# Two-layer modulated block: forgetting attention, gated convolution and squared-ReLU MLPs

A Trainium2 kernel in raw Bass, and a series of changes to it. Each change is traced through the code, then its result is given.

The kernel runs 256 tokens of width 2048 through a forgetting-attention layer, a gated short-convolution layer, a squared-ReLU MLP after each, and a final norm. Work is cut into units of 512 output columns. Each unit streams its weights in eight pairs that the scalar engine rounds to a high part, the vector engine reduces to a low remainder, and the tensor engine multiplies into PSUM banks 0 to 3. Hooks in the eight slots of a unit interleave other work: the modulation vectors accumulated in `acc`, norm transposes in banks 4 to 7, attention, and residual adds through `scratch`. Every engine runs its own program, and counting semaphores such as `split_used`, `hi_ready`, `stat_step` and `mod_ready` order one engine against another and one instruction against a later one on the same engine.

## The inputs

The reference program's inputs, by name, type and shape:

~~~text
x: float32 [1, 256, 2048]
c: float32 [1, 2048]
ada_w: float32 [2, 2048, 12288]
ada_b: float32 [2, 12288]
norm_mix: float32 [2, 2048]
norm_mlp: float32 [2, 2048]
fox_w_in: float32 [1, 2048, 6160]
fox_b_f: float32 [1, 16]
fox_w_out: float32 [1, 2048, 2048]
conv_w_in: float32 [1, 2048, 6144]
conv_w: float32 [1, 3, 2048]
conv_w_out: float32 [1, 2048, 2048]
mlp_w_up: float32 [2, 2048, 8192]
mlp_w_down: float32 [2, 8192, 2048]
final_norm: float32 [2048]
~~~

## The kernel

This version passes the check below. Parts that the changes do not touch are left out, as marked.

~~~python
from contextlib import ExitStack
import concourse.bass as bass
from concourse import mybir
F32 = mybir.dt.float32
F32R = mybir.dt.float32r
ACT = mybir.ActivationFunctionType
ALU = mybir.AluOpType
AX = mybir.AxisListType
P = 128
D = 2048
T = 256
H = 16
DH = D // H
FF = 4 * D
NMOD = 6
EPS = 1e-6
SCALE = float(DH) ** -0.5
MASKED = -1.0e30
KC = D // P
TT = T // P
NU = 512
NB = NU // P
NG = D // NU
QK = 4
NQ = KC // QK
EK = 2
NE = KC // EK
WR = 4
SLICES = FF // D
VROWS = 96
U_QKV = 0
U_OUT0 = U_QKV + 3 * NG
U_MLP0 = U_OUT0 + NG
U_CONV = U_MLP0 + 2 * NG * SLICES
# ... lines 35 to 37 left out
PARTS = [(0, 0), (0, 1), (0, 2), (0, 3), (0, 4), (0, 5), (1, 0), (1, 1), (1, 3), (1, 2), (1, 4), (1, 5)]
SH_MIX0, SC_MIX0, _, SH_MLP0, SC_MLP0, _, SH_MIX1, SC_MIX1, SH_MLP1, _, SC_MLP1, _ = range(12)
GATE = {(0, 2): 0, (0, 5): 1, (1, 2): 2, (1, 5): 3}
A_START = 2 * NG
ADA = ([(b, n) for n in range(NG) for b in (SC_MIX0, SH_MIX0)]
       + [(b, n) for b in (3, 4, 2, 5, 6, 7, 8, 9, 10, 11) for n in range(NG)])
A_MLP0 = A_START + 3 * NG
A_CONV = A_MLP0 + 4 * NG
A_MLP1 = A_CONV + 2 * NG
A_END = A_MLP1 + NG
RING = 6
START_DVE = 3
DENSE = [2] * 8
LIGHT = [1] * 8
MOST = [2, 2, 2, 2, 2, 2, 1, 1]
HALF = [2, 1, 2, 1, 2, 1, 2, 1]
NONE = [0] * 8
def plan(counts):
    first, done, ends = [], 0, []
    for per_slot in counts:
        row = []
        for s in per_slot:
            row.append((done, done + s))
            done += s
            while len(ends) < done // KC:
                ends.append(len(first) * NE + len(row) - 1)
        first.append(row)
    return first, ends
PLAN_QKV = plan([NONE] + [DENSE, LIGHT] + [DENSE, DENSE, LIGHT] * 3 + [MOST, MOST, MOST, [2, 2, 2, 0, 0, 0, 0, 0]])
PLAN_SLICE = plan([NONE, HALF, HALF, HALF, HALF, LIGHT, LIGHT, NONE])
PLAN_CONV = plan([NONE, DENSE, [1] * 7 + [0]] + [MOST, MOST, [1] * 7 + [0]] * 3)
def build(nc, x, c, ada_w, ada_b, norm_mix, norm_mlp, fox_w_in, fox_b_f, fox_w_out,
          conv_w_in, conv_w, conv_w_out, mlp_w_up, mlp_w_down, final_norm, out):
    ctx = ExitStack()
    with ctx:
        def sb(name, shape, dt=F32):
            return ctx.enter_context(nc.sbuf_tensor(name, shape, dt))
        def sem(name):
            return ctx.enter_context(nc.semaphore(name))
        def over(tensors):
            with ExitStack() as shared:
                return [shared.enter_context(nc.sbuf_tensor(*t)) for t in tensors]
# ... lines 80 to 135 left out
        nf_dram = nc.dram_tensor("nf_dram", (2, H, T), F32, kind="Internal").ap()
        ps = ctx.enter_context(nc.psum_tensor("ps", [P, 8, NU], F32))
        SUM = 7
        MIX_GAIN = [vcol[:, 0, KC * (1 + l):KC * (2 + l)] for l in range(2)]
        MLP_GAIN = [vcol[:, 0, KC * (3 + l):KC * (4 + l)] for l in range(2)]
# ... lines 141 to 202 left out
        block0_done = sem("block0_done")
        gated0 = sem("gated0")
        added0 = sem("added0")
        added = sem("added")
        relu = sem("relu")
        relu2 = sem("relu2")
        hid_hi = sem("hid_hi")
        hid_ready = sem("hid_ready")
        conv_zero = sem("conv_zero")
        conv_copied = sem("conv_copied")
        conv_in = sem("conv_in")
        conv_tap = sem("conv_tap")
        conv_step = sem("conv_step")
        conv_gated = sem("conv_gated")
        conv_hi = sem("conv_hi")
        conv_ready = sem("conv_ready")
# ... lines 219 to 222 left out
        def ds(start, size):
            return bass.ds(start, size)
        class Unit:
            def __init__(self, u, par, before):
                self.u, self.par, self.before = u, par, before
            def chan(self):
                return ps[:, 2 * self.par:2 * self.par + 2, :].rearrange("p b (j t) -> p (b j) t", t=T)
            def tok(self):
                return ps[:, 2 * self.par:2 * self.par + 2, :]
        def at(u):
            return Unit(u, u % 2, u // 2)
        def at_mlp(base, s, n):
            return Unit(base + 2 * NG * s + n, n % 2, base // 2 + NG * s + n // 2)
        def quarter(w, row0, q, col, width=NU):
            return w.rearrange("(k p) n -> p k n", p=P)[:, ds(row0 + QK * q, QK), ds(col, width)]
        def ada_quarter(i, q):
            b, n = ADA[i]
            layer, part = PARTS[b]
            return quarter(ada_w[layer], 0, q, D * part + NU * n)
        def cols(n):
            return slice(NU * n, NU * (n + 1))
        def sums_of(plan_, overrides={}):
            at_sum, at_store = {}, {}
            for i, end in enumerate(plan_[1]):
                s, t = overrides.get(i, (end + 2, end + 3))
                at_sum[s] = i
                at_store[t] = i
            return at_sum, at_store
        QKV_SUM, QKV_STORE = sums_of(PLAN_QKV, {2 * NG: (8 * 3 * NG + 5, 8 * 3 * NG + 6), 3 * NG - 1: (123, 123)})
        SLICE_SUM, SLICE_STORE = sums_of(PLAN_SLICE)
        CONV_SUM, CONV_STORE = sums_of(PLAN_CONV)
        @block.sync
        def _(sp):
            sp.dma_start(vrow[0:KC, 0, :], c.rearrange("b (k p) -> (b k) p", p=P)).then_inc(c_arrived, 16)
            def unit(u, w, row0, col, qs_=range(NQ), first=False):
                for q in qs_:
                    if not first:
# ... lines 260 to 292 left out
        def _(pool):
            pool.memset(ident[:, :], 0.0).then_inc(const_ready, 1)
            pool.memset(ident_r[:, :].bitcast(F32), 0.0).then_inc(const_ready, 1)
            pool.memset(causal[:, :].bitcast(F32), 0.0).then_inc(const_ready, 1)
# ... lines 297 to 319 left out
        def _(pe):
# ... lines 321 to 345 left out
            def pairs(un, src, multiply=chan_pair, ready=None, after=None, es=range(NE)):
                for e in es:
                    if e == 0 and not (isinstance(un.u, int) and un.u < 2):
                        pe.wait_ge(evacuated[un.par], un.before)
                    pe.wait_ge(split_ready, NE * un.u + e + 1)
                    if ready is not None:
                        ready(e)
                    multiply(un, e, src).then_inc(split_used, 1)
                    if after is not None and e in after:
                        after[e]()
            def by_block(un, src, ready=None, after=None):
                pairs(un, src, tok_pair, ready=ready, after=after, es=range(NE // 2))
                for e in range(NE // 2, NE):
# ... lines 359 to 363 left out
                for e in range(NE // 2, NE):
                    tok_pair(un, e, src, [1]).then_inc(split_used, 1)
            def ada_sum(i, slot, is_gate):
                pe.wait_ge(ada_steps, KC * (i - A_START + 1))
                pe.wait_ge(mod_ready, i)
                if is_gate:
                    last = mm(ps[:, SUM, :], ones[:, :], acc[:, slot, :], start=True, stop=True)
# ... lines 371 to 374 left out
                last.then_inc(ada_summed, 1)
            def sums(table, first, n, is_gate, extra=None):
                hooks = {}
                for e in range(NE):
                    calls = []
                    if NE * n + e in table:
                        i = table[NE * n + e]
                        calls.append(lambda i=i: ada_sum(first + i, i % 2, is_gate(i)))
                    if extra is not None and e in extra:
                        calls.append(extra[e])
                    if calls:
                        hooks[e] = lambda calls=calls: [f() for f in calls]
                return hooks
            pe.wait_ge(const_ready, 11)
            pe.wait_ge(c_arrived, 16)
            turn(ps[:, 4, 0:KC], vrow[0:KC, 0, :], ident[0:KC, 0:KC]).then_inc(c_turned, 1)
            pe.wait_ge(c_step, 5)
            def start_tile(i, q):
                t = NQ * i + q
                if q == 0 and i >= 2:
                    pe.wait_ge(mod_ready, i - 1)
                pe.wait_ge(start_arrived[t % RING], 16 * (t // RING + 1))
                for k in range(QK * q + START_DVE, QK * (q + 1)):
                    for j in range(NB):
                        last = mm(ps[:, 6 + i % 2, j:j + 1], start_ring[:, t % RING, k % QK, P * j:P * (j + 1)],
                                  ca[:, k:k + 1], start=(k == START_DVE and j == 0), stop=False, skip_group_check=True)
                last.then_inc(start_used, 1)
# ... lines 402 to 413 left out
            def turn_x(m):
# ... lines 415 to 422 left out
                last.then_inc(x_turned, 1)
            def h_chunks(i):
                return lambda e: pe.wait_ge(h_ready, NE * i + e + 1)
            first = at(0)
# ... lines 427 to 497 left out
            def qkv_gate(i):
                return i >= 2 * NG
# ... lines 500 to 508 left out
            def mid_chunks(sem_, n):
                return lambda e: e % 2 or pe.wait_ge(sem_, n + e // 2 + 1)
            for n in range(NG):
                hooks = sums(QKV_SUM, A_START, U_OUT0 + n, qkv_gate, None if n else {2: lambda: mix_values(NG - 1)})
# ... lines 513 to 516 left out
            def turn_pair(i, e, blocks=range(TT)):
                for a in blocks:
                    pe.wait_ge((scaled0, scaled1)[a], NQ * (i - 1) + e // 2 + 1)
                    for j in range(EK):
                        last = turn(ps[:, 4 + 2 * (e % 2) + j, P * a:P * (a + 1)],
                                    scratch[:, (e // 2) % 2, a, P * (EK * (e % 2) + j):P * (EK * (e % 2) + j + 1)], ident[:, :])
                if 1 in blocks:
                    last.then_inc(h_turned, 1)
            def norm(i):
                pe.wait_ge(mod_ready, (0, A_MLP0, A_CONV, A_MLP1)[i])
                turn_pair(i, 0, [0])
                turn_pair(i, 1, [0])
                turn_pair(i, 0, [1])
                turn_pair(i, 1, [1])
            def next_pair(i):
                return {e: (lambda e=e: turn_pair(i, e + 2)) for e in range(NE - 2)}
            def mlp_slice(base, s, l, first_ada=None, is_gate=False, norm_i=None):
                for n in range(2 * NG):
                    un = at_mlp(base, s, n)
                    extra = next_pair(norm_i) if norm_i is not None and n == 0 else None
                    hooks = extra if first_ada is None else sums(SLICE_SUM, first_ada, n, lambda i: is_gate, extra)
                    if n < NG:
                        pairs(un, h, ready=h_chunks(norm_i) if norm_i is not None and n == 0 else None, after=hooks)
                        continue
                    ready = mid_chunks(hid_ready, NG * SLICES * l + NG * s) if n == NG else None
                    if n == 2 * NG - 1:
                        by_block(un, mid, after=hooks)
                    else:
                        pairs(un, mid, tok_pair, ready=ready, after=hooks)
# ... lines 546 to 566 left out
        def _(act):
            op = nc.scalar.activation
            def split(u, i):
                e = (WR + i) % NE
                if e % 2 == 0:
                    act.wait_ge(raw_arrived[e // 2], 16 * (u + 1 + (WR + i) // NE))
                act.wait_ge(split_used, NE * u + i + 1)
                op(w_hi[:, e % WR], raw[:, e // 2, EK * (e % 2):EK * (e % 2 + 1)], ACT.Copy).then_inc(hi_ready, 1)
            def split_first(e):
                if e % 2 == 0:
                    act.wait_ge(raw_arrived[e // 2], 16)
                if e >= WR:
                    act.wait_ge(split_used, e - WR + 1)
                op(w_hi[:, e % WR], raw[:, e // 2, EK * (e % 2):EK * (e % 2 + 1)], ACT.Copy).then_inc(hi_ready, 1)
            def body(un, first=None, after=None, last=False):
                for i in range(NE):
                    if first is not None and i in first:
                        first[i]()
                    if i < WR or not last:
                        split(un.u, i)
                    if after is not None and i in after:
                        after[i]()
            def done(un):
                act.wait_ge(split_used, NE * un.u + NE)
# ... lines 591 to 603 left out
            act.dma_start(wf[:, :, :], fox_w_in[0].rearrange("(k p) n -> p k n", p=P)[:, :, 3 * D:3 * D + H]).then_inc(wf_arrived, 16)
            act.wait_ge(c_step, 1)
            op(ce[:, 0, :], c_col[:, :], ACT.Exp, scale=-1.0).then_inc(c_exp, 1)
            def square(i, n, a):
                count = i * TT * NG + TT * n + a
                if count:
                    act.wait_ge(squared, count)
                op(hb[:, a, :, :].rearrange("p k t -> p (k t)"), xr[:, a, cols(n)], ACT.Square,
                   accum_out=ss[:, a, n:n + 1]).then_inc(squared, 1)
            def take_root(i, a):
                act.wait_ge(stat_step, 3 if i == 0 else 10 * i + 4 * a)
                op(root[:, a:a + 1] if i else root[:, :], recip[:, a:a + 1] if i else recip[:, :], ACT.Sqrt
                   ).then_inc(root_ready, 1)
            act.wait_ge(x_arrived, 16)
            for n in range(NG):
                for a in range(TT):
                    square(0, n, a)
# ... lines 621 to 623 left out
            def scale_x(m):
# ... lines 625 to 627 left out
                for a in range(TT):
                    op(scratch[:, m % 2, a, :], xr[:, a, cols(m)], ACT.Copy, scale=inv[:, a:a + 1]).then_inc(x_scaled, 1)
            def copy_x(m):
                act.wait_ge(x_turned, m + 1)
                op(xnT[:, NB * m:NB * (m + 1), :],
                   ps[:, 2 + 2 * (m % 2):4 + 2 * (m % 2), :].rearrange("p b (j t) -> p (b j) t", t=T),
                   ACT.Copy).then_inc(x_copied, 1)
            scale_x(0)
            scale_x(1)
# ... lines 637 to 642 left out
            act.wait_ge(wf_arrived, 16)
            op(wf_hi[:, :, :], wf[:, :, :], ACT.Copy).then_inc(wf_split, 1)
            def high(i, e):
                act.wait_ge(mod_even, NE * i + e + 1)
                op(h[:, EK * e:EK * (e + 1), 0, :], hb[:, e % 2, :, :], ACT.Copy).then_inc(h_hi, 1)
            def start_pair(e):
                act.wait_ge(gain_ready, e // 2 + 1)
                act.wait_ge(mod_ready, 2 * (e // 2) + 2)
                act.wait_ge(x_copied, e // 2 + 1)
                if e >= 2:
# ... lines 653 to 667 left out
            def forget_half():
                act.wait_ge(f_done, 1)
                op(f_half, ps[0:H, 4, T:2 * T], ACT.Copy).then_inc(f_act, 1)
# ... lines 671 to 675 left out
            def forget_rows():
                act.wait_ge(f_done, 3)
                op(nf_hi[:, :], ps[0:H, 6, 0:T], ACT.Copy, scale=-1.0).then_inc(f_act, 1)
# ... lines 679 to 697 left out
            def round_probs(g):
                act.wait_ge(turned, g + 1)
                op(pa_hi, ps[:, 4:6, :].rearrange("p b (j t) -> p (b j) t", t=T), ACT.Copy).then_inc(pt_hi_ready, 1)
                op(pb_hi, ps[:, 6, :].rearrange("p (j t) -> p j t", t=P), ACT.Copy).then_inc(pt_hi_ready, 1)
# ... lines 702 to 705 left out
            def round_qkv(u):
# ... lines 707 to 709 left out
                if t == 2:
                    op(vs[:, :, 0, :], un.tok(), ACT.Copy).then_inc(qkv_hi, 1)
                else:
                    act.wait_ge(pv_done, g)
                    op((qs, ks)[t][:, :, 0, :], un.chan(), ACT.Copy, scale=SCALE if t == 0 else 1.0).then_inc(qkv_hi, 1)
            for u in range(3 * NG):
                g, t = u // 3, u % 3
# ... lines 717 to 735 left out
            def square_after(i, r0, n, a):
                act.wait_ge(added, r0 + n + 1)
                square(i, n, a)
            def residual(un, n, r0, norm_i=None, after=None, last=False):
                hooks = dict(after or {})
                if norm_i is not None and n:
                    hooks[2] = lambda: [square_after(norm_i, r0, n - 1, a) for a in range(TT)]
                if n < NG - 1:
                    body(un, None, hooks)
                    return
                for i in range(WR):
                    split(un.u, i)
                    if i in hooks:
                        hooks[i]()
                if norm_i is not None:
                    act.wait_ge(added0, r0 // NG + 1)
                    square(norm_i, n, 0)
                if not last:
                    split(un.u, 4)
                if norm_i is not None:
                    take_root(norm_i, 0)
                if norm_i is not None and not last:
                    scale0(norm_i, 0)
                    scale0(norm_i, 1)
                if not last:
                    split(un.u, 5)
                if norm_i is not None:
                    act.wait_ge(added, r0 + NG)
                    square(norm_i, n, 1)
                    take_root(norm_i, 1)
                if last:
                    return
                split(un.u, 6)
                if norm_i is not None:
                    norm_pair(norm_i, 0)
                split(un.u, 7)
                if norm_i is not None:
                    norm_pair(norm_i, 1)
                    scale0(norm_i, 2)
                    norm_pair(norm_i, 2)
            def scale0(i, m):
                act.wait_ge(inv_ready, TT * i + 1)
                if m >= 2:
                    act.wait_ge(h_turned, NE * (i - 1) + 2 * m - 2)
                op(scratch[:, m % 2, 0, :], xr[:, 0, cols(m)], ACT.Copy, scale=inv[:, 0:1]).then_inc(scaled0, 1)
            def norm_pair(i, e):
                shift = (0, SH_MLP0, SH_MIX1, SH_MLP1)[i]
# ... lines 783 to 793 left out
            def rest_of_norm(i):
                return {0: lambda: [norm_pair(i, 3), scale0(i, 3)], 1: lambda: norm_pair(i, 4), 2: lambda: norm_pair(i, 5),
                        3: lambda: norm_pair(i, 6), 4: lambda: norm_pair(i, 7)}
            def load_gate(layer, part, n_added):
                act.wait_ge(added, n_added)
                act.dma_start(gate[:, :], ada_b[layer:layer + 1, D * part:D * (part + 1)].broadcast_to([P, D])
                              ).then_inc(gate_arrived, 16)
            def first_gate():
                round_attn(NG - 1)
                act.dma_start(gate[:, :], ada_b[0:1, 2 * D:3 * D].broadcast_to([P, D])).then_inc(gate_arrived, 16)
            for n in range(NG):
                residual(at(U_OUT0 + n), n, R_OUT0, 1,
                         None if n else {0: lambda: round_probs(NG - 1), 3: first_gate})
            def hidden(un, n, hid, n_added):
                half = scratch[:, n % 2, :, :]
                flat_half = half.rearrange("p a n -> p (a n)").rearrange("p (j t) -> p j t", j=NB)
                done(un)
                act.wait_ge(added, n_added)
                if n >= 2:
                    act.wait_ge(hid_ready, hid - 1)
                op(flat_half, un.chan(), ACT.Relu).then_inc(evacuated[un.par], 1)
                act.wait_ge(evacuated[un.par], un.before + 1)
                op(half, half, ACT.Square).then_inc(relu2, 1)
                act.wait_ge(relu2, hid + 1)
                op(mid[:, NB * n:NB * (n + 1), 0, :], flat_half, ACT.Copy).then_inc(hid_hi, 1)
            def mlp_slice(base, s, l, norm_before=None, gate_part=None, norm_after=None, last=False):
                hid = SLICES * NG * l + NG * s
                r0 = (R_MLP0, R_MLP1)[l] + NG * s
                for n in range(NG):
                    un = at_mlp(base, s, n)
                    hooks = {7: lambda: hidden(un, n, hid + n, r0)}
                    if n == 0 and norm_before is not None:
                        hooks.update(rest_of_norm(norm_before))
                        hooks[5] = lambda: load_gate(l, gate_part, r0)
                    body(un, None, hooks)
                for n in range(NG):
                    final = None
                    if last and n == 0:
                        final = {0: load_final}
                    residual(at_mlp(base, s, NG + n), n, r0, norm_after, final, last=last and n == NG - 1)
            def load_final():
                act.dma_start(final_row[:, :], final_norm.rearrange("(o n) -> o n", o=1).broadcast_to([P, D])
                              ).then_inc(final_arrived, 16)
            mlp_slice(U_MLP0, 0, 0, norm_before=1, gate_part=5)
            with act.Fori(1, SLICES - 1) as s:
                mlp_slice(U_MLP0, s, 0)
            mlp_slice(U_MLP0, SLICES - 1, 0, norm_after=2)
            def conv_copy(i):
# ... lines 842 to 844 left out
                act.wait_ge(conv_ready, g)
                op((conv_b, conv_c)[t][:, :, :], un.chan(), ACT.Copy).then_inc(evacuated[un.par], 1)
            def conv_first_tap(g):
                act.wait_ge(conv_in, g + 1)
# ... lines 849 to 852 left out
            def conv_round(g):
                act.wait_ge(conv_gated, g + 1)
                op(mid[:, NB * g:NB * (g + 1), 0, :], conv_y, ACT.Copy).then_inc(conv_hi, 1)
            for i in range(3 * NG):
                g, t = i // 3, i % 3
# ... lines 858 to 871 left out
            for a in range(TT):
                act.wait_ge(inv_ready, TT * 4 + a + 1)
                act.wait_ge(final_step, NG - 1 + a + 1)
                op(y[:, a, D // 2:D], y[:, a, D // 2:D], ACT.Copy, scale=inv[:, a:a + 1]).then_inc(y_ready_act[a], 1)
                act.wait_ge(y_ready_act[a], 1)
                act.dma_start(out[0].rearrange("(a p) n -> p a n", p=P)[:, a, D // 2:D], y[:, a, D // 2:D]).then_inc(out_written, 16)
        @block.vector
        def _(dve):
            v = nc.vector
            def split(u, i):
                e = (WR + i) % NE
                dve.wait_ge(hi_ready, NE * u + WR + i + 1)
                v.tensor_tensor(w_lo[:, e % WR], raw[:, e // 2, EK * (e % 2):EK * (e % 2 + 1)],
                                w_hi[:, e % WR].bitcast(F32), ALU.subtract).then_inc(split_ready, 1)
            def split_first(e):
                split(-1, WR + e)
            def ada_step(k, slot, src, col, steps, count):
                if k == 0:
                    v.tensor_scalar(acc[:, slot, :], src, ca[:, col:col + 1], None, ALU.mult).then_inc(steps, 1)
                else:
                    dve.wait_ge(steps, count)
                    v.scalar_tensor_tensor(acc[:, slot, :], src, ca[:, col:col + 1], acc[:, slot, :],
                                           ALU.mult, ALU.add).then_inc(steps, 1)
            def ada(i0, steps):
                for step in range(*steps):
                    i, k = step // KC, step % KC
                    if k == 0 and (not isinstance(i0, int) or i0 + i > A_START):
                        dve.wait_ge(ada_summed, i0 + i - A_START - 1)
                    q = k // QK
                    if k % QK == 0:
                        dve.wait_ge(ada_arrived[q % 2], 16 * (2 * (i0 + i - A_START) + q // 2 + 1))
                    ada_step(k, i % 2, ada_raw[:, q % 2, k % QK, :], k, ada_steps, KC * (i0 + i - A_START) + k)
            def store_columns(i, col, bank, summed):
                dve.wait_ge(*summed)
                v.tensor_tensor(mod[:, ds(col, NB)], ps[:, bank, 0:NB], bias_of(col), ALU.add).then_inc(mod_ready, 1)
            def bias_of(col):
                return ada_bias[:, ds(col, NB)]
            def ada_store(i, col):
                store_columns(i, col, SUM, (ada_summed, i - A_START + 1))
            def gate_store(i, n, n_gate):
                dve.wait_ge(ada_summed, i - A_START + 1)
                dve.wait_ge(gate_arrived, 16 * n_gate)
                v.tensor_tensor(gate[:, cols(n)], ps[:, SUM, :], gate[:, cols(n)], ALU.add).then_inc(mod_ready, 1)
            def body(un, first=None, after=None, steps=None, i0=0, last=False):
                for i in range(NE):
                    if first is not None and i in first:
                        first[i]()
                    if i < WR or not last:
                        split(un.u, i)
                    if after is not None and i in after:
                        after[i]()
                    if steps is not None:
                        ada(i0, steps[i])
            def done(un):
                dve.wait_ge(split_used, NE * un.u + NE)
            stats = [0]
            def stat(instruction):
                instruction.then_inc(stat_step, 1)
                stats[0] += 1
                dve.wait_ge(stat_step, stats[0])
            def inverse_rms(a, calls):
                stat(v.reciprocal(recip[:, a], ms[:, a]))
# ... lines 934 to 942 left out
            dve.wait_ge(c_turned, 1)
            v.tensor_copy(c_col[:, :], ps[:, 4, 0:KC]).then_inc(c_step, 1)
            dve.wait_ge(c_exp, 1)
            v.tensor_scalar(ce[:, 1, :], ce[:, 0, :], 1.0, None, ALU.add).then_inc(c_step, 1)
            dve.wait_ge(c_step, 2)
            v.reciprocal(ce[:, 0, :], ce[:, 1, :]).then_inc(c_step, 1)
            dve.wait_ge(c_step, 3)
            v.tensor_tensor(ca[:, :], c_col[:, :], ce[:, 0, :], ALU.mult).then_inc(c_step, 1)
            dve.wait_ge(c_step, 4)
            v.memset(ss_part[:, :], 0.0).then_inc(c_step, 1)
            def start_tile(i, q):
                t = NQ * i + q
                if q == 0 and i >= 2:
                    dve.wait_ge(start_summed, i - 1)
                dve.wait_ge(start_arrived[t % RING], 16 * (t // RING + 1))
                for j in range(START_DVE):
                    ada_step(START_DVE * q + j, i % 2, start_ring[:, t % RING, j, :], QK * q + j, start_steps,
                             START_DVE * t + j)
            def start_store(i):
                b, n = ADA[i]
                store_columns(i, KC * b + NB * n, 6 + i % 2, (start_summed, i + 1))
# ... lines 964 to 980 left out
            for i in range(A_START):
                for q in range(NQ):
                    start_tile(i, q)
                    if i and q == 0:
                        start_store(i - 1)
                        if i % 2 == 1:
                            dve.wait_ge(vec_ready, 2)
                            dve.wait_ge(mod_ready, i)
                            gain_of(0, i // 2, SC_MIX0, MIX_GAIN[0])
                    if (i, q) == (0, 1):
# ... lines 991 to 1007 left out
            def forget_log():
                dve.wait_ge(f_act, 3)
                v.scalar_tensor_tensor(f_log, f_z, 0.0, f_e, ALU.min, ALU.subtract).then_inc(f_step, 1)
# ... lines 1011 to 1018 left out
            def maxima(g):
                f_g = f_tok[:, :, NB * g:NB * (g + 1)]
                dve.wait_ge(scores_done, g + 1)
                v.tensor_reduce(row_max[:, 0, :], ps[:, 6, :].rearrange("p (j t) -> p j t", t=P), AX.X, ALU.max
                                ).then_inc(max_step, 1)
                v.tensor_reduce(row_max[:, 1, :], ps[:, 4:6, :].rearrange("p b (j t) -> p (b j) t", t=T), AX.X, ALU.max
                                ).then_inc(max_step, 1)
                dve.wait_ge(max_step, 4 * g + 2)
                dve.wait_ge(f_rows, 2)
                v.tensor_tensor(row_max[:, :, :], row_max[:, :, :], f_g, ALU.add).then_inc(max_step, 1)
                dve.wait_ge(max_step, 4 * g + 3)
                v.tensor_tensor(exp_bias[:, :, :], f_g, row_max[:, :, :], ALU.subtract).then_inc(max_step, 1)
            def normalise(g):
                dve.wait_ge(exp_done, 8 * g + 8)
                v.reciprocal(row_inv[:, :, :], row_sum[:, :, :]).then_inc(norm_p, 1)
                dve.wait_ge(norm_p, 3 * g + 1)
                for b, pr in enumerate((prob0, prob1)):
                    n = P * (b + 1)
                    v.tensor_tensor(pr, pr, row_inv[:, b, :].rearrange("p (j o) -> p j o", o=1).broadcast_to([P, NB, n]),
                                    ALU.mult).then_inc(norm_p, 1)
# ... lines 1039 to 1048 left out
            def low_qkv(u):
                un = at(u)
                t = u % 3
                dve.wait_ge(qkv_hi, u + 1)
                if t == 2:
                    v.tensor_tensor(vs[:, :, 1, :], un.tok(), vs[:, :, 0, :].bitcast(F32),
                                    ALU.subtract).then_inc(evacuated[un.par], 1)
                    return
                dst = (qs, ks)[t]
                v.scalar_tensor_tensor(dst[:, :, 1, :], un.chan(), SCALE if t == 0 else 1.0, dst[:, :, 0, :].bitcast(F32),
                                       ALU.mult, ALU.subtract).then_inc(evacuated[un.par], 1)
            def stores(table, n, store, extra=None):
                hooks = dict(extra or {})
                for e in range(NE):
                    if NE * n + e in table:
                        i = table[NE * n + e]
                        other = hooks.get(e)
                        hooks[e] = (lambda i=i, other=other: [store(i), other and other()])
                return hooks
# ... lines 1068 to 1089 left out
                    extra = {0: lambda: low_probs(g - 1), 3: lambda: low_attn(g - 1)}
                elif t == 1 and g == 0:
                    extra = {1: forget_logits, 3: forget_log, 5: forget_copy, 7: forget_rows}
                elif t == 2:
                    extra = {3: lambda: maxima(g), 5: lambda: normalise(g)}
                body(at(u), {7: lambda: low_qkv(u)}, stores(QKV_STORE, u, qkv_store, extra), PLAN_QKV[0][u], A_START)
            def gate_ready(r, n):
                if not isinstance(r, int):
                    return
                first = {R_OUT0: A_START + 2 * NG, R_MLP0: A_MLP0, R_OUT1: A_CONV, R_MLP1: A_MLP1}.get(r)
                if first is not None:
                    dve.wait_ge(mod_ready, first + n + 1)
            def add_gated(un, n, r):
                done(un)
                gate_ready(r, n)
                tmp = scratch[:, n % 2, :, :]
                v.tensor_tensor(tmp, un.tok(), gate[:, cols(n)].rearrange("p (o n) -> p o n", o=1).broadcast_to([P, TT, NU]),
                                ALU.mult).then_inc(evacuated[un.par], 1)
                dve.wait_ge(evacuated[un.par], un.before + 1)
                v.tensor_tensor(xr[:, :, cols(n)], xr[:, :, cols(n)], tmp, ALU.add).then_inc(added, 1)
            def add_block(un, n, a, closed):
                tmp = scratch[:, n % 2, a, :]
                mult = v.tensor_tensor(tmp, ps[:, 2 * un.par + a, :], gate[:, cols(n)], ALU.mult)
                if a == 0:
                    mult.then_inc(gated0, 1)
                    dve.wait_ge(gated0, closed + 1)
                else:
                    mult.then_inc(evacuated[un.par], 1)
                    dve.wait_ge(evacuated[un.par], un.before + 1)
                v.tensor_tensor(xr[:, a, cols(n)], xr[:, a, cols(n)], tmp, ALU.add).then_inc(added0 if a == 0 else added, 1)
            def stats_early(i):
                dve.wait_ge(squared, TT * NG * i + TT * (NG - 1))
                stat(v.tensor_reduce(ss_part[:, :], ss[:, :, 0:NG - 1], AX.X, ALU.add))
                v.tensor_scalar(ss_part[:, :], ss_part[:, :], D * EPS, None, ALU.add).then_inc(stat_step, 1)
                stats[0] += 1
            def stats_block(i, a):
                dve.wait_ge(squared, TT * NG * i + TT * (NG - 1) + a + 1)
                dve.wait_ge(stat_step, stats[0])
                stat(v.tensor_scalar(ms[:, a:a + 1], ss[:, a, NG - 1:NG], ss_part[:, a:a + 1], 1.0 / D, ALU.add, ALU.mult))
                inverse_rms(slice(a, a + 1), TT * i - 1 + a)
            def scale1(i, m):
                dve.wait_ge(inv_ready, TT * i + 2)
                if m >= 2:
                    dve.wait_ge(h_turned, NE * (i - 1) + 2 * m - 2)
                v.tensor_scalar(scratch[:, m % 2, 1, :], xr[:, 1, cols(m)], inv[:, 1:2], None, ALU.mult).then_inc(scaled1, 1)
            def norm_pair(i, e):
                shift = (0, SH_MLP0, SH_MIX1, SH_MLP1)[i]
# ... lines 1137 to 1144 left out
            def rest_of_norm(i):
                return {0: lambda: [norm_pair(i, 3), scale1(i, 3)], 1: lambda: norm_pair(i, 4), 2: lambda: norm_pair(i, 5),
                        3: lambda: norm_pair(i, 6), 4: lambda: norm_pair(i, 7)}
            def norm_gain(i):
                scale, gains, stored = ((0, None, 0), (SC_MLP0, MLP_GAIN[0], A_START + 2 * NG),
                                        (SC_MIX1, MIX_GAIN[1], A_MLP0 + 3 * NG), (SC_MLP1, MLP_GAIN[1], A_MLP1))[i]
                dve.wait_ge(mod_ready, stored)
                gain_of(i, None, scale, gains)
            def output(n):
                dve.wait_ge(final_arrived, 16)
                dve.wait_ge(added, R_MLP1 + NG * (SLICES - 1) + n + 1)
                v.tensor_tensor(y[:, :, cols(n)], xr[:, :, cols(n)],
                                final_row[:, cols(n)].rearrange("p (o n) -> p o n", o=1).broadcast_to([P, TT, NU]),
                                ALU.mult).then_inc(final_step, 1)
            def output_block(n, a):
                dve.wait_ge(*((added0, R_MLP1 // NG + SLICES), (added, R_MLP1 + NG * SLICES))[a])
                v.tensor_tensor(y[:, a, cols(n)], xr[:, a, cols(n)], final_row[:, cols(n)], ALU.mult).then_inc(final_step, 1)
            def output_scale(a):
                dve.wait_ge(inv_ready, TT * 4 + a + 1)
                v.tensor_scalar(y[:, a, 0:D // 2], y[:, a, 0:D // 2], inv[:, a:a + 1], None, ALU.mult).then_inc(y_ready[a], 1)
            def residual(un, n, r, norm_i=None, after=None, steps=None, i0=0, last=False):
                hooks = dict(after or {})
                if n < NG - 1:
                    body(un, {7: lambda: add_gated(un, n, r)}, hooks, steps, i0)
                    return
                for i in range(WR):
                    split(un.u, i)
                    if i in hooks:
                        hooks[i]()
                    if steps is not None:
                        ada(i0, steps[i])
                if norm_i is not None:
                    stats_early(norm_i)
                    if not last:
                        norm_gain(norm_i)
                closed = r // NG if isinstance(r, int) else closed_of(r)
                gate_ready(r, n)
                dve.wait_ge(block0_done, closed + 1)
                add_block(un, n, 0, closed)
                if last:
                    output_block(n, 0)
                    stats_block(norm_i, 0)
                    output_scale(0)
                else:
                    split(un.u, 4)
                    if norm_i is not None:
                        stats_block(norm_i, 0)
                    split(un.u, 5)
                done(un)
                add_block(un, n, 1, closed)
                if last:
                    output_block(n, 1)
                    stats_block(norm_i, 1)
                    output_scale(1)
                    return
                if norm_i is not None:
                    stats_block(norm_i, 1)
                    scale1(norm_i, 0)
                    scale1(norm_i, 1)
                    norm_pair(norm_i, 0)
                split(un.u, 6)
                if norm_i is not None:
                    norm_pair(norm_i, 1)
                split(un.u, 7)
                if norm_i is not None:
                    scale1(norm_i, 2)
                    norm_pair(norm_i, 2)
            for n in range(NG):
                u = U_OUT0 + n
                extra = None if n else {0: lambda: low_probs(NG - 1), 3: lambda: low_attn(NG - 1)}
                residual(at(u), n, R_OUT0, 1, stores(QKV_STORE, u, qkv_store, extra), PLAN_QKV[0][u], A_START)
            def low_hidden(n, hid):
                dve.wait_ge(hid_hi, hid + 1)
                v.tensor_tensor(mid[:, NB * n:NB * (n + 1), 1, :],
                                scratch[:, n % 2, :, :].rearrange("p a n -> p (a n)").rearrange("p (j t) -> p j t", j=NB),
                                mid[:, NB * n:NB * (n + 1), 0, :].bitcast(F32), ALU.subtract).then_inc(hid_ready, 1)
            def mlp_slice(base, s, l, i0=None, store=None, norm_before=None, norm_after=None, last=False):
                hid = SLICES * NG * l + NG * s
                r = (R_MLP0, R_MLP1)[l] + NG * s
                for n in range(2 * NG):
                    un = at_mlp(base, s, n)
                    extra = {}
                    if n == 0 and norm_before is not None:
                        extra = rest_of_norm(norm_before)
                    if 0 < n <= NG:
                        extra[0] = lambda: low_hidden(n - 1, hid + n - 1)
                    if last and n > NG:
                        extra[1] = lambda: output(n - NG - 1)
                    hooks = extra if store is None else stores(SLICE_STORE, n, store, extra)
                    steps = None if store is None else PLAN_SLICE[0][n]
                    if n < NG:
                        body(un, None, hooks, steps, i0)
                    else:
                        residual(un, n - NG, r, norm_after, hooks, steps, i0, last=last and n == 2 * NG - 1)
            def gate_of(layer, first):
                return lambda n: gate_store(first + n, n, GATE[(layer, 5)] + 1)
            mlp_slice(U_MLP0, 0, 0, A_MLP0, gate_of(0, A_MLP0), norm_before=1)
# ... lines 1242 to 1245 left out
            mlp_slice(U_MLP0, SLICES - 1, 0, A_MLP0 + NG * (SLICES - 1),
                      lambda n: ada_store(A_MLP0 + NG * (SLICES - 1) + n, KC * SH_MLP1 + NB * n), norm_after=2)
            def conv_input(g):
                un = at(U_CONV + 3 * g + 2)
                done(un)
                dve.wait_ge(conv_zero, 1)
                dve.wait_ge(conv_copied, 0) if False else None
                dve.wait_ge(evacuated[1 - un.par], at(U_CONV + 3 * g + 1).before + 1)
                v.tensor_tensor(conv_u[:, :, 2:T + 2], conv_c[:, :, :], un.chan(), ALU.mult).then_inc(evacuated[un.par], 1)
                dve.wait_ge(evacuated[un.par], un.before + 1)
                v.memset(row_sum[:, :, :], 0.0).then_inc(conv_in, 1)
            def conv_taps(g):
                dve.wait_ge(conv_tap, g + 1)
# ... lines 1259 to 1288 left out
_INS = ['x', 'c', 'ada_w', 'ada_b', 'norm_mix', 'norm_mlp', 'fox_w_in', 'fox_b_f', 'fox_w_out', 'conv_w_in',
        'conv_w', 'conv_w_out', 'mlp_w_up', 'mlp_w_down', 'final_norm']
def kernel(**inputs):
# ... lines 1292 to 1297 left out
    for name in _INS:
        a = _np.ascontiguousarray(inputs[name])
        arrays[f"in_{name}_dram"] = a
        args.append(nc.dram_tensor(f"in_{name}_dram", a.shape, _mybir.dt.from_np(a.dtype), kind="ExternalInput").ap())
    args.append(nc.dram_tensor("out_dram", (1, T, D), F32, kind="ExternalOutput").ap())
# ... lines 1303 to 1306 left out
~~~

## The check

Each version is built for the chip and then run in the instruction-level simulator with its race detector on. The run must end, and the outputs must be finite and agree with the reference within bounds. A version can fail by a data race (a PSUM bank conflict among them), a semaphore race, a deadlock, NaN or inf, wrong values, a read of memory that it has not written, or a refusal by the build. The simulator fills memory that was never written with NaN and refuses most reads of bytes that still belong to an earlier tile.

## Change 1, to the kernel above

~~~diff
--- before.py
+++ after.py
@@ -1227,7 +1227,7 @@
                     if n == 0 and norm_before is not None:
                         extra = rest_of_norm(norm_before)
                     if 0 < n <= NG:
-                        extra[0] = lambda: low_hidden(n - 1, hid + n - 1)
+                        extra[3] = lambda: low_hidden(n - 1, hid + n - 1)
                     if last and n > NG:
                         extra[1] = lambda: output(n - NG - 1)
                     hooks = extra if store is None else stores(SLICE_STORE, n, store, extra)
@@ -1249,7 +1249,6 @@
                 un = at(U_CONV + 3 * g + 2)
                 done(un)
                 dve.wait_ge(conv_zero, 1)
-                dve.wait_ge(conv_copied, 0) if False else None
                 dve.wait_ge(evacuated[1 - un.par], at(U_CONV + 3 * g + 1).before + 1)
                 v.tensor_tensor(conv_u[:, :, 2:T + 2], conv_c[:, :, :], un.chan(), ALU.mult).then_inc(evacuated[un.par], 1)
                 dve.wait_ge(evacuated[un.par], un.before + 1)
~~~

The change moves `low_hidden` in the vector engine's `mlp_slice` from hook 0 to hook 3 and deletes a disabled wait on `conv_copied`. Two things are to be checked: whether `scratch[:, n % 2]` keeps its values until the later `low_hidden` has read them, and whether `hid_ready` reaches the counts awaited in `mid_chunks` and `hidden` without a circular wait.

`body` runs `split(un.u, i)` and then `after[i]()`, so `low_hidden(n - 1, hid + n - 1)` now follows the fourth split of unit `n`. Let H be the `hid_ready` count at the start of a slice. The scalar engine overwrites `scratch[:, (n - 1) % 2]` in `hidden` of unit n + 1, which waits for `hid_ready` at `hid - 1`, here H + n, the increment of this same `low_hidden`. The first `add_gated` waits in `done(un)` for pair 7 of unit 4, and pair 6 has waited for H + 4, so all four reads are over.

In unit 4 `mid_chunks` waits at e = 0, 2, 4, 6 for H + 1 to H + 4. Units 1 to 3 supply the first three. H + 4 follows the vector split of slot 3, which needs `split_used` at NE * u + 4, so only pairs 0 to 3, and those need H + 2. `hidden` of units 2 and 3 needs H + 1 and H + 2, supplied in units 1 and 2. The deleted line never called its wait.

Verdict: it passes the check.

Result: the version passed the check.

## Change 2, on top of change 1

~~~diff
--- before.py
+++ after.py
@@ -206,10 +206,10 @@
         added = sem("added")
         relu = sem("relu")
         relu2 = sem("relu2")
+        hid_turned = sem("hid_turned")
         hid_hi = sem("hid_hi")
         hid_ready = sem("hid_ready")
         conv_zero = sem("conv_zero")
-        conv_copied = sem("conv_copied")
         conv_in = sem("conv_in")
         conv_tap = sem("conv_tap")
         conv_step = sem("conv_step")
@@ -244,12 +244,12 @@
         def sums_of(plan_, overrides={}):
             at_sum, at_store = {}, {}
             for i, end in enumerate(plan_[1]):
-                s, t = overrides.get(i, (end + 2, end + 3))
+                s, t = overrides.get(i, (end + 4, end + 5))
                 at_sum[s] = i
                 at_store[t] = i
             return at_sum, at_store
         QKV_SUM, QKV_STORE = sums_of(PLAN_QKV, {2 * NG: (8 * 3 * NG + 5, 8 * 3 * NG + 6), 3 * NG - 1: (123, 123)})
-        SLICE_SUM, SLICE_STORE = sums_of(PLAN_SLICE)
+        SLICE_SUM, SLICE_STORE = sums_of(PLAN_SLICE, {NG - 1: (58, 59)})
         CONV_SUM, CONV_STORE = sums_of(PLAN_CONV)
         @block.sync
         def _(sp):
@@ -388,7 +388,7 @@
             pe.wait_ge(const_ready, 11)
             pe.wait_ge(c_arrived, 16)
             turn(ps[:, 4, 0:KC], vrow[0:KC, 0, :], ident[0:KC, 0:KC]).then_inc(c_turned, 1)
-            pe.wait_ge(c_step, 5)
+            pe.wait_ge(c_step, 4)
             def start_tile(i, q):
                 t = NQ * i + q
                 if q == 0 and i >= 2:
@@ -530,13 +530,23 @@
                 turn_pair(i, 1, [1])
             def next_pair(i):
                 return {e: (lambda e=e: turn_pair(i, e + 2)) for e in range(NE - 2)}
+            def turn_hidden(n, hid):
+                pe.wait_ge(relu2, hid + 1)
+                pe.wait_ge(hid_ready, hid)
+                for j in range(NB):
+                    for a in range(TT):
+                        last = turn(ps[:, 4 + j // 2, T * (j % 2) + P * a:T * (j % 2) + P * (a + 1)],
+                                    scratch[:, n % 2, a, P * j:P * (j + 1)], ident[:, :])
+                last.then_inc(hid_turned, 1)
             def mlp_slice(base, s, l, first_ada=None, is_gate=False, norm_i=None):
                 for n in range(2 * NG):
                     un = at_mlp(base, s, n)
                     extra = next_pair(norm_i) if norm_i is not None and n == 0 else None
+                    if 0 < n <= NG:
+                        extra = {2: lambda: turn_hidden(n - 1, NG * SLICES * l + NG * s + n - 1)}
                     hooks = extra if first_ada is None else sums(SLICE_SUM, first_ada, n, lambda i: is_gate, extra)
                     if n < NG:
-                        pairs(un, h, ready=h_chunks(norm_i) if norm_i is not None and n == 0 else None, after=hooks)
+                        pairs(un, h, tok_pair, ready=h_chunks(norm_i) if norm_i is not None and n == 0 else None, after=hooks)
                         continue
                     ready = mid_chunks(hid_ready, NG * SLICES * l + NG * s) if n == NG else None
                     if n == 2 * NG - 1:
@@ -806,16 +816,17 @@
                          None if n else {0: lambda: round_probs(NG - 1), 3: first_gate})
             def hidden(un, n, hid, n_added):
                 half = scratch[:, n % 2, :, :]
-                flat_half = half.rearrange("p a n -> p (a n)").rearrange("p (j t) -> p j t", j=NB)
                 done(un)
                 act.wait_ge(added, n_added)
                 if n >= 2:
-                    act.wait_ge(hid_ready, hid - 1)
-                op(flat_half, un.chan(), ACT.Relu).then_inc(evacuated[un.par], 1)
+                    act.wait_ge(hid_turned, hid - 1)
+                op(half, un.tok(), ACT.Relu).then_inc(evacuated[un.par], 1)
                 act.wait_ge(evacuated[un.par], un.before + 1)
                 op(half, half, ACT.Square).then_inc(relu2, 1)
-                act.wait_ge(relu2, hid + 1)
-                op(mid[:, NB * n:NB * (n + 1), 0, :], flat_half, ACT.Copy).then_inc(hid_hi, 1)
+            def round_hidden(n, hid):
+                act.wait_ge(hid_turned, hid + 1)
+                op(mid[:, NB * n:NB * (n + 1), 0, :], ps[:, 4:6, :].rearrange("p b (j t) -> p (b j) t", t=T),
+                   ACT.Copy).then_inc(hid_hi, 1)
             def mlp_slice(base, s, l, norm_before=None, gate_part=None, norm_after=None, last=False):
                 hid = SLICES * NG * l + NG * s
                 r0 = (R_MLP0, R_MLP1)[l] + NG * s
@@ -825,11 +836,15 @@
                     if n == 0 and norm_before is not None:
                         hooks.update(rest_of_norm(norm_before))
                         hooks[5] = lambda: load_gate(l, gate_part, r0)
+                    if n:
+                        hooks[3] = lambda: round_hidden(n - 1, hid + n - 1)
                     body(un, None, hooks)
                 for n in range(NG):
-                    final = None
+                    final = {}
+                    if n == 0:
+                        final[3] = lambda: round_hidden(NG - 1, hid + NG - 1)
                     if last and n == 0:
-                        final = {0: load_final}
+                        final[0] = load_final
                     residual(at_mlp(base, s, NG + n), n, r0, norm_after, final, last=last and n == NG - 1)
             def load_final():
                 act.dma_start(final_row[:, :], final_norm.rearrange("(o n) -> o n", o=1).broadcast_to([P, D])
@@ -895,7 +910,7 @@
             def ada(i0, steps):
                 for step in range(*steps):
                     i, k = step // KC, step % KC
-                    if k == 0 and (not isinstance(i0, int) or i0 + i > A_START):
+                    if k == 0 and (not isinstance(i0, int) or i0 + i > A_START + 1):
                         dve.wait_ge(ada_summed, i0 + i - A_START - 1)
                     q = k // QK
                     if k % QK == 0:
@@ -949,7 +964,6 @@
             dve.wait_ge(c_step, 3)
             v.tensor_tensor(ca[:, :], c_col[:, :], ce[:, 0, :], ALU.mult).then_inc(c_step, 1)
             dve.wait_ge(c_step, 4)
-            v.memset(ss_part[:, :], 0.0).then_inc(c_step, 1)
             def start_tile(i, q):
                 t = NQ * i + q
                 if q == 0 and i >= 2:
@@ -1216,7 +1230,7 @@
             def low_hidden(n, hid):
                 dve.wait_ge(hid_hi, hid + 1)
                 v.tensor_tensor(mid[:, NB * n:NB * (n + 1), 1, :],
-                                scratch[:, n % 2, :, :].rearrange("p a n -> p (a n)").rearrange("p (j t) -> p j t", j=NB),
+                                ps[:, 4:6, :].rearrange("p b (j t) -> p (b j) t", t=T),
                                 mid[:, NB * n:NB * (n + 1), 0, :].bitcast(F32), ALU.subtract).then_inc(hid_ready, 1)
             def mlp_slice(base, s, l, i0=None, store=None, norm_before=None, norm_after=None, last=False):
                 hid = SLICES * NG * l + NG * s
~~~

The change computes the MLP hidden units token-major, transposes them through `ps[:, 4:6, :]` in `turn_hidden`, shifts the sum and store slots, and drops the `ss_part` memset. Two things are to be checked: whether `hid_turned`, `hid_hi` and `hid_ready` order every reuse of `scratch` and those banks, and whether `ss_part` is written before every read of it.

With H units finished before a slice, `turn_hidden(n - 1, ...)` waits for `relu2` at H + n, the finished square, and for `hid_ready` at H + n - 1. The latter is the previous `low_hidden`, which had itself waited for `hid_hi`, so both readers of `ps[:, 4:6, :]` are done before new transposes land. In unit 0 `h_chunks` has passed all eight norm pairs before `relu2` can rise. `hidden` of unit n waits for `hid_turned` at H + n - 1, so the half of `scratch` it overwrites has been transposed; units 0 and 1 wait for `added`. In unit 4 the turn follows pair 2 and needs H + 3, supplied in unit 3. Scalar and vector work at hook 3 need pair 3, and pair 6 alone needs H + 4, so no circle forms.

`stats_early` writes all of `ss_part` by `tensor_reduce`, and `stat` waits for it before the in-place add. `stats_block` waits for `stats[0]` before its read. `ca` makes `c_step` 4, the count the tensor engine now awaits. The shifted sums and stores keep their waits in `mod_ready`, `ada_summed` and `gate_ready`; with the override the last gate tile of a slice is stored in slot 59, hook 3 of unit 7, before `gate_ready` in `residual` awaits it.

Verdict: it passes the check.

Result: the version passed the check.

## Change 3, on top of change 2

~~~diff
--- before.py
+++ after.py
@@ -65,7 +65,7 @@
     return first, ends
 PLAN_QKV = plan([NONE] + [DENSE, LIGHT] + [DENSE, DENSE, LIGHT] * 3 + [MOST, MOST, MOST, [2, 2, 2, 0, 0, 0, 0, 0]])
 PLAN_SLICE = plan([NONE, HALF, HALF, HALF, HALF, LIGHT, LIGHT, NONE])
-PLAN_CONV = plan([NONE, DENSE, [1] * 7 + [0]] + [MOST, MOST, [1] * 7 + [0]] * 3)
+PLAN_CONV = plan([NONE, DENSE, [1] * 7 + [0]] + [HALF, DENSE, [1] * 7 + [0]] * 3)
 def build(nc, x, c, ada_w, ada_b, norm_mix, norm_mlp, fox_w_in, fox_b_f, fox_w_out,
           conv_w_in, conv_w, conv_w_out, mlp_w_up, mlp_w_down, final_norm, out):
     ctx = ExitStack()
@@ -964,6 +964,7 @@
             dve.wait_ge(c_step, 3)
             v.tensor_tensor(ca[:, :], c_col[:, :], ce[:, 0, :], ALU.mult).then_inc(c_step, 1)
             dve.wait_ge(c_step, 4)
+            v.memset(ss_part[:, :], 0.0).then_inc(c_step, 1)
             def start_tile(i, q):
                 t = NQ * i + q
                 if q == 0 and i >= 2:
@@ -1230,7 +1231,7 @@
             def low_hidden(n, hid):
                 dve.wait_ge(hid_hi, hid + 1)
                 v.tensor_tensor(mid[:, NB * n:NB * (n + 1), 1, :],
-                                ps[:, 4:6, :].rearrange("p b (j t) -> p (b j) t", t=T),
+                                scratch[:, n % 2, :, :].rearrange("p a n -> p (a n)").rearrange("p (j t) -> p j t", j=NB),
                                 mid[:, NB * n:NB * (n + 1), 0, :].bitcast(F32), ALU.subtract).then_inc(hid_ready, 1)
             def mlp_slice(base, s, l, i0=None, store=None, norm_before=None, norm_after=None, last=False):
                 hid = SLICES * NG * l + NG * s
~~~

The change swaps the `MOST, MOST` rows of `PLAN_CONV` for `HALF, DENSE`, restores the `ss_part` memset, and makes `low_hidden` read `scratch` instead of `ps[:, 4:6, :]`. Two things are to be checked: whether `CONV_SUM` and `CONV_STORE` still place each sum before its `acc` slot is reused, and whether `low_hidden`'s operands match element for element.

The new rows give 12 + 16 + 7 = 35 steps per group, the same 35 as 14 + 14 + 7. Tiles end in slots 15, 29, 38, 51, 60, 73, 83, 94 and are summed four slots later: 19, 33, 42, 55, 64, 77, 87, 98. Tiles 2 to 7 start in slots 30, 38, 52, 61, 74, 83, each after the sum of the tile two places before, and `ada` waits for `ada_summed` too. This place holds.

`hidden` fills `scratch` from `un.tok()`, so partition p, block a, column n holds token 128a + p and hidden unit n. `mid[:, ..., 0, :]` is copied from the transposed banks, so partition p, chunk j, column t holds hidden unit 128j + p and token t. `low_hidden` merely regroups `scratch` into four runs of 256. At p = 0, j = 0, t = 1 it subtracts hidden unit 0 of token 1 from hidden unit 1 of token 0. The low part should be a rounding remainder; high plus low now gives the untransposed value. `hid_hi` orders the read, so the numbers are finite, and the down projection multiplies the wrong activations.

Verdict: it gives wrong values.

Result: the version gave wrong values.

~~~text
output 0 (1, 256, 2048): relative error 1.395e+00 (under 2e-2 is asked for); farthest at (0, 221, 1158): -66.5334701538086 for 48.33445739746094
~~~

## Change 4, on top of change 2

~~~diff
--- before.py
+++ after.py
@@ -65,7 +65,7 @@
     return first, ends
 PLAN_QKV = plan([NONE] + [DENSE, LIGHT] + [DENSE, DENSE, LIGHT] * 3 + [MOST, MOST, MOST, [2, 2, 2, 0, 0, 0, 0, 0]])
 PLAN_SLICE = plan([NONE, HALF, HALF, HALF, HALF, LIGHT, LIGHT, NONE])
-PLAN_CONV = plan([NONE, DENSE, [1] * 7 + [0]] + [MOST, MOST, [1] * 7 + [0]] * 3)
+PLAN_CONV = plan([NONE, DENSE, [1] * 7 + [0]] + [HALF, DENSE, [1] * 7 + [0]] * 3)
 def build(nc, x, c, ada_w, ada_b, norm_mix, norm_mlp, fox_w_in, fox_b_f, fox_w_out,
           conv_w_in, conv_w, conv_w_out, mlp_w_up, mlp_w_down, final_norm, out):
     ctx = ExitStack()
~~~

The change replaces the `MOST, MOST` rows in the repeated part of `PLAN_CONV` with `HALF, DENSE`. Two things are to be checked: whether every slot in `CONV_SUM` and `CONV_STORE` falls on a hook that runs after its tile's last `ada_step`, and whether each `acc` slot is summed before the tile two places later overwrites it.

`HALF`, `DENSE` and the last row hold 12 + 16 + 7 = 35 steps, as 14 + 14 + 7 did, so the plan still has 128 steps, eight tiles of 16. The tiles end in slots 15, 29, 38, 51, 60, 73, 83, 94. `sums_of` places sums at 19, 33, 42, 55, 64, 77, 87, 98 and stores one slot later. The last pair is slots 2 and 3 of unit 12, where the old rows also put it. A sum waits in `ada_sum` for steps the vector engine issues four slots earlier; the split of that slot waits for no pair in `split_used` beyond that slot's, which the tensor engine has passed.

Tiles 2 to 7 begin at steps 32, 48, 64, 80, 96, 112, in slots 30, 38, 52, 61, 74, 83. The tiles sharing their `acc` slot are summed at 19, 33, 42, 55, 64, 77, all earlier, and `ada` awaits `ada_summed` at `k == 0`. Each sum also awaits the previous store in `mod_ready`: 20 precedes 33, 34 precedes 42, and so on to 88 before 98.

Verdict: it passes the check.

Result: the version passed the check.

## Change 5, to the kernel above

~~~diff
--- before.py
+++ after.py
@@ -1165,7 +1165,7 @@
             def residual(un, n, r, norm_i=None, after=None, steps=None, i0=0, last=False):
                 hooks = dict(after or {})
                 if n < NG - 1:
-                    body(un, {7: lambda: add_gated(un, n, r)}, hooks, steps, i0)
+                    body(un, {7: lambda: add_gated(un, n, r + n)}, hooks, steps, i0)
                     return
                 for i in range(WR):
                     split(un.u, i)
~~~

The change passes `r + n` instead of `r` to `add_gated` in the vector engine's `residual`, and so to the lookup in `gate_ready`. Two things are to be checked: whether `gate[:, cols(n)]` is stored before `add_gated` reads it for every `n` below `NG - 1`, and whether `r + n` selects no wait that `mod_ready` cannot yet satisfy.

Each residual group adds NG = 4 to `added`, and `r` is that count at its start, so the keys of `gate_ready` lie at least 4 apart. With `r + n`, n = 0 still waits, while n = 1 and 2 find no key. In the first residual their gate tiles, plan tiles 9 and 10, are stored in slots 107 and 116 and read at the start of slots 111 and 119. Right after each store, `ada` issues steps k = 4 and 5, and k = 5 waits in `ada_steps` for k = 4, an instruction behind the store. VectorE's queue is strict FIFO, as the Trainium skill's PSUM page states, so that wait covers the store. In a slice of `PLAN_SLICE` the stores fall in slots 31 and 42 and the reads in 47 and 55; in `PLAN_CONV` tiles 1 and 2 are stored in slots 31 and 40, and the reads lie beyond slot 103. Awaited `ada` steps stand between in each.

For n = 0 the awaited count stays `first + 1`. The two other lookups return no wait, a register `r` returns early, and `residual` keeps its own `gate_ready(r, n)` for the last block, so no count is raised.

Verdict: it passes the check.

Result: the version passed the check.

## Change 6, to the kernel above

~~~diff
--- before.py
+++ after.py
@@ -750,10 +750,9 @@
                 if norm_i is not None:
                     act.wait_ge(added0, r0 // NG + 1)
                     square(norm_i, n, 0)
+                    take_root(norm_i, 0)
                 if not last:
                     split(un.u, 4)
-                if norm_i is not None:
-                    take_root(norm_i, 0)
                 if norm_i is not None and not last:
                     scale0(norm_i, 0)
                     scale0(norm_i, 1)
~~~

The change moves the scalar engine's `take_root(norm_i, 0)` in `residual` from after `split(un.u, 4)` to directly after `square(norm_i, n, 0)`. Two things are to be checked: whether `root` and `recip` are free of earlier uses when the square root runs, and whether `stat_step` can reach the awaited count before the scalar engine issues `split(un.u, 4)`.

`take_root(norm_i, 0)` keeps its count, 10 for norm 1, and only changes places with `split(un.u, 4)`. That split touches `raw` and `w_hi`, neither of which the square root uses. Whatever the count ordered for `recip` and `root` it still orders, so this place holds.

Take the first residual with a norm, unit `U_OUT0 + 3` = 15. On the vector engine, `residual` issues `stats_early`, `add_block(un, n, 0, closed)`, then `split(un.u, 4)`, and only then `stats_block(norm_i, 0)`. The reciprocal that the square root reads is issued inside `stats_block`, and count 10 covers it, since the kernel above is free of races with that count. `stats_early` contributes only the two increments before.

The vector `split(15, 4)` waits for `hi_ready` at 8 * 15 + 4 + 4 + 1 = 129. The scalar engine's copies through `split(15, 3)` make 128, and copy 129 is its `split(15, 4)`, now behind `take_root`. The scalar engine waits for `stat_step`, the vector engine for `hi_ready`, and each increment stands behind the other's wait, so neither moves again.

Verdict: it deadlocks.

Result: the version deadlocked.

~~~text
DeadlockException: Deadlock detected!
simulate(): machine quiescent with 23 timeline(s) still parked — deadlock:
  core 0 I-1139: parked on SemWait { wait: SyncWait { sync_type: semaphore, id: 133, ant_name: Some("ada_steps"), wait_mode: sem_ge_imm, wait_value: Some(196), wait_reg: None }, receive_overhead_ns: 8 }
  core 0 I-15962: parked on SemWait { wait: SyncWait { sync_type: semaphore, id: 143, ant_name: Some("stat_step"), wait_mode: sem_ge_imm, wait_value: Some(10), wait_reg: None }, receive_overhead_ns: 8 }
  core 0 I-15964: parked on DeviceAcquire { device: Engine { engine: Activation, component: WAIT_STAGE }, role: OTHER, parts: DeviceParts { mask: 65535, mode: 0 } }
[cut]
~~~

## Change 7, on top of change 5

~~~diff
--- before.py
+++ after.py
@@ -611,7 +611,7 @@
                 op(hb[:, a, :, :].rearrange("p k t -> p (k t)"), xr[:, a, cols(n)], ACT.Square,
                    accum_out=ss[:, a, n:n + 1]).then_inc(squared, 1)
             def take_root(i, a):
-                act.wait_ge(stat_step, 3 if i == 0 else 10 * i + 4 * a)
+                act.wait_ge(stat_step, 3 if i == 0 else 5 + 10 * (i - 1) + 4 + 4 * a)
                 op(root[:, a:a + 1] if i else root[:, :], recip[:, a:a + 1] if i else recip[:, :], ACT.Sqrt
                    ).then_inc(root_ready, 1)
             act.wait_ge(x_arrived, 16)
@@ -750,10 +750,9 @@
                 if norm_i is not None:
                     act.wait_ge(added0, r0 // NG + 1)
                     square(norm_i, n, 0)
+                    take_root(norm_i, 0)
                 if not last:
                     split(un.u, 4)
-                if norm_i is not None:
-                    take_root(norm_i, 0)
                 if norm_i is not None and not last:
                     scale0(norm_i, 0)
                     scale0(norm_i, 1)
@@ -1093,15 +1092,8 @@
                 elif t == 2:
                     extra = {3: lambda: maxima(g), 5: lambda: normalise(g)}
                 body(at(u), {7: lambda: low_qkv(u)}, stores(QKV_STORE, u, qkv_store, extra), PLAN_QKV[0][u], A_START)
-            def gate_ready(r, n):
-                if not isinstance(r, int):
-                    return
-                first = {R_OUT0: A_START + 2 * NG, R_MLP0: A_MLP0, R_OUT1: A_CONV, R_MLP1: A_MLP1}.get(r)
-                if first is not None:
-                    dve.wait_ge(mod_ready, first + n + 1)
             def add_gated(un, n, r):
                 done(un)
-                gate_ready(r, n)
                 tmp = scratch[:, n % 2, :, :]
                 v.tensor_tensor(tmp, un.tok(), gate[:, cols(n)].rearrange("p (o n) -> p o n", o=1).broadcast_to([P, TT, NU]),
                                 ALU.mult).then_inc(evacuated[un.par], 1)
@@ -1178,7 +1170,6 @@
                     if not last:
                         norm_gain(norm_i)
                 closed = r // NG if isinstance(r, int) else closed_of(r)
-                gate_ready(r, n)
                 dve.wait_ge(block0_done, closed + 1)
                 add_block(un, n, 0, closed)
                 if last:
~~~

The change lowers `take_root`'s `stat_step` count by one for `i` above 0, moves `take_root(norm_i, 0)` ahead of `split(un.u, 4)`, and removes `gate_ready` with its calls. Two things are to be checked: whether each `gate_store` completes before `add_gated` or `add_block` reads `gate`, and whether `stat_step` can reach `take_root`'s count before the scalar engine's `split(un.u, 4)`.

`QKV_STORE` puts plan tile `2 * NG` in slot 8 * 12 + 6 = 102, slot 6 of unit 12. That tile is `ADA[16]`, part (0, 2), so its store writes `gate[:, 0:512]`. `add_gated` of unit 12 runs as `first[7]`, ahead of that slot's split. In the version it starts from, `gate_ready` waited there for `mod_ready` 17, the store's own increment. Now only `done(un)` remains: `split_used` at 104, which pair 7 raises after vector splits no later than slot 3.

One vector instruction lies between, step k = 12 of tile 9. Its `ada_steps` wait covers k = 11, issued in slot 5 before the store. No wait therefore covers the write of `gate`, and its read races. The Trainium skill's VectorE page measures that one intervening vector operation removes the stale read in the cases it tried, so the detector's rule is broken here whether or not the chip would read stale data.

The second place is a further fault. In unit 15 `take_root` precedes the scalar `split(un.u, 4)`, while `stats_block`, which supplies even the lowered count, follows the vector one: a circle. Unit 12 comes first, so the race is met first.

Verdict: it fails with a data race.

Result: the version failed with a data race.

~~~text
RaceCondition: Single-core race (core 0)
READ(gate) without proper synchronization with prior op WRITE(gate) which is DVE instruction #461, but this READ is only synchronized with DVE instructions through #459.
Prior Instruction I-19182 : DVE TensorTensor wait:S[gate_arrived]>=16 out=[dt.float32@gate_set:[[2048, 128], [1, 512]]] in=[dt.float32@ps_set+3584:[[4096, 128], [1, 512]], dt.float32@gate_set:[[2048, 128], [1, 512]]] op=AluOpType.add  update:S[mod_ready]++1
Current Instruction I-19187 : DVE TensorTensor wait:S[split_used]>=104 out=[dt.float32@scratch_set:[[2048, 128], [1, 1024]]] in=[dt.float32@ps_set:[[4096, 128], [1, 1024]], dt.float32@gate_set:[[2048, 128], [0, 2], [1, 512]]] op=AluOpType.mult  update:S[evacuated0]++1
~~~
